# A change to a kernel

A Trainium2 kernel in raw Bass. Each change is traced through the code before it is run; then its result is given, and at the end why.

## The inputs

From the reference program:

~~~python
D_MODEL = 1024
BATCH = 1
SEQ = 512
DEPTH = 2
DEC_BATCH = 1
DEC_SEQ = 32
PAST_LEN = 1024
CHUNK = 64
N_EVEN = (DEPTH + 1) // 2
N_ODD = DEPTH // 2
EPS = 1e-6
A_CHUNK = 128
A_WIDTH = D_MODEL // 2
A_HEADS = 4
A_GROUP = A_WIDTH // A_HEADS
B_HEAD_DIM = 64
B_Q_HEADS = (D_MODEL // 2) // B_HEAD_DIM
B_KV_HEADS = 2
B_GROUPS = B_Q_HEADS // B_KV_HEADS
B_WINDOW = 128
B_WIN_CHUNKS = B_WINDOW // CHUNK
B_QW = B_Q_HEADS * B_HEAD_DIM
B_KW = B_KV_HEADS * B_HEAD_DIM
ROPE_DIMS = B_HEAD_DIM // 4
ROPE_THETA = 500000.0
AB_IN = 2 * A_WIDTH + B_QW + 2 * B_KW
AB_OUT = A_WIDTH + B_QW
C_WINDOWS = (2, 4, 8, 16)
C_GROUPS = len(C_WINDOWS)
C_GROUP = D_MODEL // C_GROUPS
C_HIST = max(C_WINDOWS) - 1
D_FF = -(-8 * D_MODEL // (3 * 256)) * 256
kernel_name = 'hybrid_streaming_encoder_step'
_drawn_inputs = setup_inputs
def setup_inputs(seed: int = 0) -> dict:
    key = jax.random.key(seed)
    ks = jax.random.split(key, 18)
    f32 = jnp.float32
    nrm = lambda k, shape, s: jax.random.normal(k, shape, f32) * s
    return {
        'x_prompt': nrm(ks[0], (BATCH, SEQ, D_MODEL), 1.0),
        'x_sample': nrm(ks[1], (DEC_BATCH, DEC_SEQ, D_MODEL), 1.0),
        'cache_b_k': nrm(ks[2], (N_EVEN, DEC_BATCH, B_WINDOW, B_KV_HEADS, B_HEAD_DIM), 1.0),
        'cache_b_v': nrm(ks[3], (N_EVEN, DEC_BATCH, B_WINDOW, B_KV_HEADS, B_HEAD_DIM), 1.0),
        'state_c_pool': nrm(ks[4], (N_ODD, DEC_BATCH, C_HIST, D_MODEL), 1.0),
        'norm_g': 1.0 + nrm(ks[5], (DEPTH, 4, D_MODEL), 0.05),
        'ab_w_in': nrm(ks[6], (N_EVEN, D_MODEL, AB_IN), D_MODEL ** -0.5),
        'a_ln_g': 1.0 + nrm(ks[7], (N_EVEN, A_WIDTH), 0.05),
        'a_ln_b': nrm(ks[8], (N_EVEN, A_WIDTH), 0.02),
        'a_ws': nrm(ks[9], (N_EVEN, A_HEADS, A_CHUNK, A_CHUNK), A_CHUNK ** -0.5),
        'a_bs': 1.0 + nrm(ks[10], (N_EVEN, A_HEADS, A_CHUNK), 0.05),
        'b_sinks': nrm(ks[11], (N_EVEN, B_Q_HEADS), 0.5),
        'ab_w_out': nrm(ks[12], (N_EVEN, AB_OUT, D_MODEL), AB_OUT ** -0.5),
        'c_w': nrm(ks[13], (N_ODD, C_GROUPS, C_GROUP, C_GROUP), C_GROUP ** -0.5),
        'c_scale': 1.0 + nrm(ks[14], (N_ODD, D_MODEL), 0.05),
        'ffn_w_in': nrm(ks[15], (DEPTH, D_MODEL, 2 * D_FF), D_MODEL ** -0.5),
        'ffn_w_out': nrm(ks[16], (DEPTH, D_FF, D_MODEL), D_FF ** -0.5),
    }
def setup_inputs(seed=0):
    import zlib
    import numpy as np
    out = dict(_drawn_inputs(seed))
    spreads = {}
    factors = {'a_ln_b': 2.956, 'b_sinks': 8.0}
    for name, (base, spread) in spreads.items():
        noise = np.random.default_rng([zlib.crc32(name.encode()), seed]).standard_normal(out[name].shape)
        drawn = base * np.exp(spread * noise) if base else spread * noise
        out[name] = __import__('jax').numpy.asarray(drawn.astype(out[name].dtype))
    for name, factor in factors.items():
        out[name] = (out[name] * factor).astype(out[name].dtype)
    return out
~~~

## The kernel

This version passes the check below. Parts that the changes do not touch are left out, as marked.

~~~python
from contextlib import ExitStack
import concourse.bass as bass
import numpy as np
from concourse import mybir
F32 = mybir.dt.float32
F32R = mybir.dt.float32r
ACT = mybir.ActivationFunctionType
ALU = mybir.AluOpType
AX = mybir.AxisListType
P = 128
D = 1024
KC = D // P
SEQ, DEC, PAST = 512, 32, 1024
TOK = SEQ + DEC
# ... lines 15 to 17 left out
CHUNK = 64
NCH = SEQ // CHUNK
HD = 64
AW = 512
AH = 4
NQ, NKV = 8, 2
# ... lines 24 to 29 left out
SCALE = HD ** -0.5
TILES = [(t * P, P) for t in range(SEQ // P)] + [(SEQ, DEC)]
NT = len(TILES)
EXT = HIST + SEQ + HIST + DEC
EXP, EXS = HIST, 2 * HIST + SEQ
# ... lines 35 to 42 stand in the diff
U_FO = (U_FI[0] + 2 * FC, U_FI[1] + 2 * FC)
U_C = U_FO[0] + 4 * KC
U_END = U_FO[1] + 4 * KC
NRAW, NSPLIT = 2, 4
# ... lines 47 to 54 left out
def unit_dmas(m):
    if U_IN + 6 <= m < U_IN + 10:
# ... lines 57 to 73 left out
def build(nc, x_prompt, x_sample, cache_k, cache_v, state, norm_g, ab_w_in, ln_g, ln_b, a_ws, a_bs, b_sinks,
          ab_w_out, c_w, c_scale, ffn_w_in, ffn_w_out, constants,
          y_p, y_s, bk_p, bv_p, cp_p, bk_s, bv_s, cp_s, av_s):
    with ExitStack() as ctx:
        def sb(name, shape, dt=F32, scope=ctx):
            return scope.enter_context(nc.sbuf_tensor(name, shape, dt))
        def sem(name):
            return ctx.enter_context(nc.semaphore(name))
        ps = ctx.enter_context(nc.psum_tensor("ps", [P, 8 * 512], F32))
        def flat(b, c0, n, p=P):
            return ps[0:p, b * 512 + c0:b * 512 + c0 + n]
        def pair(b):
            return ps[:, b * 512:(b + 2) * 512].rearrange("p (b n) -> p b n", b=2)[:, :, 0:HALF]
        def halves(ap):
            return ap.rearrange("p (b n) -> p b n", b=2)
        h = sb("h", [P, KC, TOK])
        xhi = sb("xhi", [P, KC, TOK], F32R)
        with ExitStack() as used:
            xlo = sb("xlo", [P, KC, TOK], F32R, used)
# ... lines 93 to 97 left out
        r_pre = sb("r_pre", [P, TOK])
        acc_post = sb("acc_post", [P, TOK])
        acc_pre = sb("acc_pre", [P, TOK])
        tmp = sb("tmp", [P, 2, TOK])
        tmp2 = sb("tmp2", [P, 2, TOK])
        ident = sb("ident", [P, P])
# ... lines 104 to 106 left out
        rstd = sb("rstd", [P, NT])
# ... lines 108 to 110 left out
        def gain(layer, j, k):
            c = (layer * 4 + j) * KC + k
            return gains[:, c:c + 1]
        def scale_c(k):
            return gains[:, 64 + k:65 + k]
        with ExitStack() as ab:
# ... lines 117 to 119 left out
            u_raw = ab_sb("u_raw", [P, AH, TOK])
            gated = ab_sb("gated", [P, AH, TOK])
            va = ab_sb("va", [P, NT, AW])
            ln_gb = ab_sb("ln_gb", [P, 2, AW])
            bs_b = ab_sb("bs_b", [P, AH, P])
            cossin = ab_sb("cossin", [P, 2, TOK])
            q_r = ab_sb("q_r", [P, 4 * TOK])
            k_r = ab_sb("k_r", [P, TOK])
            v_t = ab_sb("v_t", [P, 4, P])
            v_even = ab_sb("v_even", [P, 4, P])
            v_s = ab_sb("v_s", [P, P])
            k_s = ab_sb("k_s", [P, P])
            wm_t = ab_sb("wm_t", [P, AH, P])
# ... lines 133 to 149 left out
        with ExitStack() as first:
            x_tok = sb("x_tok", [P, NT, D], F32, first)
            gain_rows = sb("gain_rows", [72, P], F32, first)
            ws = sb("ws", [P, AH, P], F32, first)
            k_cache = sb("k_cache", [CHUNK, P], F32, first)
# ... lines 155 to 168 left out
        w_loaded = [sem(f"w_loaded{i}") for i in range(NRAW)]
        w_hi, w_lo, w_used = sem("w_hi"), sem("w_lo"), sem("w_used")
        x_loaded = [sem(f"x_loaded{i}") for i in range(NT)]
        ident_loaded, gains_loaded, rope_loaded = sem("ident_loaded"), sem("gains_loaded"), sem("rope_loaded")
        ws_loaded, bs_loaded, ln_loaded = sem("ws_loaded"), sem("bs_loaded"), sem("ln_loaded")
        sinks_loaded, kc_loaded, vc_loaded = sem("sinks_loaded"), sem("kc_loaded"), sem("vc_loaded")
        hist_loaded, inverse_loaded = sem("hist_loaded"), sem("inverse_loaded")
        set_up, set_sample, set_stats, set_gaps = sem("set_up"), sem("set_sample"), sem("set_stats"), sem("set_gaps")
        gains_turned, gains_ready = sem("gains_turned"), sem("gains_ready")
        x_turned, h_first, x_squared = sem("x_turned"), sem("h_first"), sem("x_squared")
        ws_turned, wm_ready, kc_turned, kc_ready = sem("ws_turned"), sem("wm_ready"), sem("kc_turned"), sem("kc_ready")
        sum_ready, rms_ready, rstd_ready = sem("sum_ready"), sem("rms_ready"), sem("rstd_ready")
        rstd_spread, r_ready = sem("rstd_spread"), sem("r_ready")
        z_evacuated, acc_zeroed, acc_added = sem("z_evacuated"), sem("acc_zeroed"), sem("acc_added")
        z_scaled, h_added, h_squared, pre_added = sem("z_scaled"), sem("h_added"), sem("h_squared"), sem("pre_added")
        normed, x_hi, x_lo = sem("normed"), sem("x_hi"), sem("x_lo")
        va_gelu, va_stats, va_bn, ln_rms_ready = sem("va_gelu"), sem("va_stats"), sem("va_bn"), sem("ln_rms_ready")
        ln_rstd_ready, va_normed, va_scaled, va_ready = sem("ln_rstd_ready"), sem("va_normed"), sem("va_scaled"), sem("va_ready")
        v_evacuated, rope_swapped, rope_sined, rope_cosined = sem("v_evacuated"), sem("rope_swapped"), sem("rope_sined"), sem("rope_cosined")
        rope_done, k_s_ready, k_turned, k_out_ready = sem("rope_done"), sem("k_s_ready"), sem("k_turned"), sem("k_out_ready")
        gate_done, gate_biased, sinks_ready = sem("gate_done"), sem("gate_biased"), sem("sinks_ready")
        scored, s_masked, topped, peaked = sem("scored"), sem("s_masked"), sem("topped"), sem("peaked")
        shifted, sink_shifted, exp_done, summed = sem("shifted"), sem("sink_shifted"), sem("exp_done"), sem("summed")
# ... lines 192 to 197 stand in the diff
        dif_early, dif_ready, win_read = sem("dif_early"), sem("dif_ready"), sem("win_read")
        pool_first = sem("pool_first")
        y_turned, y_ready_act, y_ready_dve = sem("y_turned"), sem("y_ready_act"), sem("y_ready_dve")
        y_stored, out_stored = sem("y_stored"), sem("out_stored")
# ... lines 202 to 286 left out
        def _(pe):
# ... lines 288 to 303 left out
            def spread(n):
                pe.wait_ge(rstd_ready, n + 1)
                for t, (t0, w) in enumerate(TILES):
                    if n == 0:
                        lhs, rhs = rstd[0:w, t:t + 1].broadcast_to([w, P]), ident[0:w, 0:w]
                    else:
                        lhs, rhs = rstd[:, t:t + 1].broadcast_to([P, P]), ident[:, P - w:P]
                    mm = pe.matmul(flat(6, P + t0, w), lhs, rhs, start=True, stop=True)
                mm.then_inc(rstd_spread, 1)
            pe.wait_ge(ident_loaded, 16)
            pe.wait_ge(gains_loaded, 32)
            pe.transpose(flat(7, 0, 72), gain_rows[:, :], ident[0:72, 0:72]).then_inc(gains_turned, 1)
            for k in range(KC):
                if k >= 4:
                    pe.wait_ge(h_first, k - 3)
                if k == 3:
                    pe.wait_ge(gains_ready, 1)
                for t, (t0, n) in enumerate(TILES):
                    if k == 0:
# ... lines 323 to 339 stand in the diff
                pe.wait_ge(w_lo, m + 1)
                pe.wait_ge(x_lo, 2 * j + 2)
                for t, (t0, n) in enumerate(TILES):
                    for c in range(2):
                        k = 2 * j + c
                        mm = product(flat(t, 0, AW, n), xhi[:, k, t0:t0 + n], xlo[:, k, t0:t0 + n],
# ... lines 346 to 351 stand in the diff
            for t, (t0, n) in enumerate(TILES):
                if t == NT - 1:
                    pe.wait_ge(va_gelu, NT)
                out = flat(5, t * P, P) if t < NT - 1 else flat(4, 0, P, n)
                for k in range(KC):
                    mm = product(out, xhi[:, k, t0:t0 + n], xlo[:, k, t0:t0 + n],
                                 whi[:, s, k * P:(k + 1) * P], wlo[:, s, k * P:(k + 1) * P], k == 0, k == KC - 1)
            mm.then_inc(w_used, 1)
# ... lines 360 to 367 stand in the diff
                    mm = both_halves(bank, m, k, xhi, xlo, k, k == 0, k == KC - 1)
                mm.then_inc(w_used, 1)
            pe.wait_ge(va_ready, NT)
            for a in range(AH):
# ... lines 372 to 376 left out
                for t, (t0, n) in enumerate(TILES):
                    mm = pe.matmul(flat(bank, t0, n), va[0:n, t, a * P:(a + 1) * P], wm_t[0:n, a, 0:n],
# ... lines 379 to 383 left out
            pe.transpose(flat(5, P, P, DEC), k_r[:, SEQ:TOK], ident[:, :]).then_inc(k_turned, 1)
            def scores(c):
# ... lines 386 to 393 left out
                if c == NCH:
                    pe.wait_ge(k_s_ready, 1)
                    pe.wait_ge(kc_ready, 1)
# ... lines 397 to 399 left out
                else:
                    for g in range(NKV):
                        r = slice(g * HD, (g + 1) * HD)
                        for j in range(2):
# ... lines 404 to 411 left out
                            if c:
                                mm = pe.matmul(flat(bank + g, col + CHUNK, CHUNK), lhs, k_r[r, (c - 1) * CHUNK:c * CHUNK],
                                               start=True, stop=True)
                mm.then_inc(scored, 1)
            def turn_probs(c):
# ... lines 417 to 421 left out
                w = CHUNK if c == 0 else P
                for j in range(2 if c == NCH else 4):
                    mm = pe.transpose(flat(6, j * P, P, w), s_sb[:, c % 2, j * P:j * P + w], ident[:, :])
                mm.then_inc(p_turned, 1)
            def weigh_values(c):
                pe.wait_ge(p_t_ready, c + 1)
# ... lines 428 to 434 stand in the diff
                w = CHUNK if c == 0 else P
                for g in range(NKV):
                    cols = slice(g * HD, (g + 1) * HD)
                    v = v_s[:, cols] if c == NCH else v_t[:, c // 2, cols] if c % 2 else v_even[0:w, c // 2, cols]
# ... lines 439 to 442 left out
            def u_step(n):
                t, k = divmod(n, KC)
                m = U_IN + 10 + t
                if k == 0:
# ... lines 447 to 449 left out
                    else:
                        pe.wait_ge(u_evacuated, t)
                mm = both_halves(0, m, k, xhi, xlo, k, k == 0, k == KC - 1)
                if k == KC - 1:
                    mm.then_inc(w_used, 1)
# ... lines 455 to 463 left out
            def mixer_out(m, j, i, first):
# ... lines 465 to 471 left out
                mm.then_inc(w_used, 1)
# ... lines 473 to 477 left out
            def ffn_layer(layer, n_post):
                base = U_FI[layer]
                xb = 8 * (2 * layer + 1)
                for k in range(KC):
                    pe.wait_ge(x_lo, xb + k + 1)
                    for j in range(3):
# ... lines 484 to 486 left out
                        if k == KC - 1:
                            mm.then_inc(w_used, 1)
# ... lines 489 to 492 left out
                pe.wait_ge(r_ready, n_post + 2)
                for k in range(KC):
                    mm = both_halves(6, base + 3, k, xhi, xlo, k, k == 0, k == KC - 1)
                mm.then_inc(w_used, 1)
                with pe.Fori(1, FC // 2) as i:
                    for j in range(4):
# ... lines 499 to 503 left out
                        mm.then_inc(w_used, 1)
                pe.wait_ge(gu_scaled, FC * (layer + 1))
                base = U_FO[layer]
                with pe.Fori(0, KC // 2) as i:
                    for d in range(2):
                        pe.wait_ge(z_evacuated, i * 2 + (8 * (2 * layer + 1) + d - 1))
                        for j, (a, b) in enumerate(PIECES):
# ... lines 511 to 515 left out
                            mm.then_inc(w_used, 1)
# ... lines 517 to 535 left out
            for e in range(2 * len(GROUPS)):
# ... lines 537 to 540 left out
                if o == 0:
                    pe.wait_ge(w_lo, m + 1)
                    pe.wait_ge(x_lo, 16 + 2 * (j + 1))
# ... lines 544 to 556 left out
                if o:
                    mm.then_inc(w_used, 1)
# ... lines 559 to 564 left out
            for k in range(KC):
                pe.wait_ge(h_added, 24 + k + 1)
                if k == 0:
                    pe.wait_ge(r_ready, 8)
# ... lines 569 to 577 left out
        def _(act):
            def hi_part(m, i=0, step=0):
                if step:
                    act.wait_ge(w_loaded[m % NRAW], i * (16 * step // NRAW) + loaded(m))
                    act.wait_ge(w_used, i * step + (m - NSPLIT + 1))
                else:
                    act.wait_ge(w_loaded[m % NRAW], loaded(m))
                    if m >= NSPLIT:
                        act.wait_ge(w_used, m - NSPLIT + 1)
                n = unit_columns(m)
                act.activation(whi[:, m % NSPLIT, 0:n], raw[:, m % NRAW, 0:n], ACT.Copy).then_inc(w_hi, 1)
            def root(n):
# ... lines 590 to 595 left out
                act.activation(rms[:, :], src, ACT.Sqrt, scale=1.0 / D, bias=eps[:, :]).then_inc(rms_ready, 1)
            def keep_spread(n, dst):
                act.wait_ge(rstd_spread, n + 1)
                act.activation(dst[:, :], flat(6, P, TOK), ACT.Copy).then_inc(r_ready, 1)
            def warm(func):
                act.activation(warmed[:, :], eps[:, :], func)
            act.dma_start(ident[:, :], constants[:, 0:P]).then_inc(ident_loaded, 16)
            act.dma_start(gain_rows[0:64, :], norm_g.rearrange("l j (k p) -> (l j k) p", p=P)).then_inc(gains_loaded, 16)
            act.dma_start(gain_rows[64:72, :], c_scale[0].rearrange("(k p) -> k p", p=P)).then_inc(gains_loaded, 16)
            act.dma_start(ws[:, :, :], a_ws[0].rearrange("h i j -> i h j")).then_inc(ws_loaded, 16)
            act.dma_start(k_cache[:, :], cache_k[0, 0, WIN - CHUNK:WIN].rearrange("t g d -> t (g d)")).then_inc(kc_loaded, 16)
            act.dma_start(v_s[CHUNK:P, :], cache_v[0, 0, WIN - CHUNK:WIN].rearrange("t g d -> t (g d)")).then_inc(vc_loaded, 16)
            act.dma_start(cossin[:, :, :], constants[:, P:P + 2 * TOK].rearrange("p (a n) -> p a n", a=2)).then_inc(rope_loaded, 16)
            act.dma_start(ln_gb[:, 0, :], ln_g[0].partition_broadcast(P)).then_inc(ln_loaded, 16)
            act.dma_start(ln_gb[:, 1, :], ln_b[0].partition_broadcast(P)).then_inc(ln_loaded, 16)
            act.dma_start(bs_b[:, :, :].rearrange("p h i -> p (h i)"),
                          a_bs[0].rearrange("h i -> (h i)").partition_broadcast(P)).then_inc(bs_loaded, 16)
            act.dma_start(sinks[:, :], b_sinks[0].partition_broadcast(P)).then_inc(sinks_loaded, 16)
# ... lines 614 to 649 stand in the diff
            act.activation(k_out[:, 0, :], flat(5, 0, P), ACT.Copy)
            act.activation(k_out[0:DEC, 1, :], flat(5, P, P, DEC), ACT.Copy).then_inc(k_out_ready, 1)
            def exps(c):
                w = CHUNK if c == 0 else P
# ... lines 654 to 658 left out
            def keep_turned(c):
# ... lines 660 to 662 left out
                w = CHUNK if c == 0 else P
                n = (2 if c == NCH else 4) * P
                act.activation(p_t[0:w, 0:n], flat(6, 0, n, w), ACT.Copy).then_inc(p_t_ready, 1)
            def attended(c):
                n = DEC if c == NCH else CHUNK
                return slice(c * CHUNK, c * CHUNK + n), flat(7, 0, 4 * n).rearrange("p (t q) -> p t q", t=4)
            def attended_hi(c):
# ... lines 670 to 701 stand in the diff
                act.activation(yhi[:, t, :], gated[:, t, :], ACT.Copy).then_inc(ya_hi, 1)
            def evacuate_z(s, n, chunk, i, step, bank, used, scale=1.0):
                act.wait_ge(w_used, i * (4 * step) + used) if step else act.wait_ge(w_used, used)
                act.activation(halves(z[:, bass.ds(i * step + chunk, 1), :].rearrange("p o n -> p (o n)"))
                               if step else halves(z[:, chunk, :]), pair(bank), ACT.Copy, scale=scale)
                if step:
                    act.wait_ge(acc_added, i * step + (8 * s + n - 1))
                elif 8 * s + n >= 2:
                    act.wait_ge(acc_added, 8 * s + n - 1)
                act.activation(halves(tmp2[:, n % 2, :]), pair(bank), ACT.Square, scale=scale).then_inc(z_evacuated, 1)
            for d in range(KC):
                evacuate_z(0, d, d, 0, 0, OUT_BANKS[d % 4], U_OUT + d + 1)
                if d < KC - 1:
                    hi_part(U_OUT + 4 + d)
            def residual(s, split, late):
# ... lines 717 to 719 left out
                for k in range(KC):
                    act.wait_ge(h_added, 8 * s + k + 1)
                    if split is not None:
                        act.activation(xhi[:, k, :], h[:, k, :], ACT.Copy, scale=split(k)).then_inc(x_hi, 1)
# ... lines 724 to 731 left out
            def ffn_layer(layer, n_post):
# ... lines 733 to 737 left out
                def tiles_pair(i, following, i2, step2):
                    for f in range(2):
                        act.wait_ge(gu_scaled, i * 2 + (FC * layer + f + 1))
                        act.activation(tmp2[:, 0, :], tmp[:, 0, :], ACT.Silu).then_inc(silu_done, 1)
                        hi_part(following + 2 * f, i2, step2)
                        act.wait_ge(m_ready, i * 2 + (FC * layer + f + 1))
                        act.activation(mhi[:, bass.ds(i * 2 + f, 1), :].rearrange("p o n -> p (o n)"), tmp2[:, 1, :],
                                       ACT.Copy).then_inc(m_hi, 1)
# ... lines 746 to 764 left out
                def evacuate_z_loop(s, d, i, bank, used):
                    act.wait_ge(w_used, i * 8 + used)
                    act.activation(halves(z[:, bass.ds(i * 2 + d, 1), :].rearrange("p o n -> p (o n)")), pair(bank), ACT.Copy)
                    act.wait_ge(acc_added, i * 2 + (8 * s + d - 1))
                    act.activation(halves(tmp2[:, d, :]), pair(bank), ACT.Square).then_inc(z_evacuated, 1)
# ... lines 770 to 772 left out
            residual(0, lambda k: gain(0, 2, k), U_OUT + 11)
            ffn_layer(0, 1)
            residual(1, None, U_C + 3)
            act.wait_ge(hist_turned, 1)
            act.activation(ext[:, :, EXS - HIST:EXS], flat(0, 0, P).rearrange("p (k n) -> p k n", k=KC)[:, :, 0:HIST],
                           ACT.Copy).then_inc(hist_ready, 1)
            root(4)
            keep_spread(4, r_pre)
            for n, k in enumerate(POOL_ORDER):
                act.wait_ge(normed, KC + n + 1)
                g = gain(1, 0, k)
                act.activation(ext[:, k, EXP:EXP + SEQ], tmp[:, n % 2, 0:SEQ], ACT.Copy, scale=g)
                act.activation(ext[:, k, EXS:EXT], tmp[:, n % 2, SEQ:TOK], ACT.Copy, scale=g).then_inc(ext_ready, 1)
            act.wait_ge(ext_turned, 1)
            act.activation(pool_out[:, 0, :], flat(2, 0, D, HIST), ACT.Copy)
            act.activation(pool_out[:, 1, :], flat(4, 0, D, HIST), ACT.Copy).then_inc(pool_out_ready, 1)
            for j, g in enumerate(GROUPS):
                act.wait_ge(dif_ready, j + 1)
                act.activation(xhi[:, 2 * g:2 * g + 2, :], dif[:, j % 2, :, :], ACT.Copy).then_inc(x_hi, 2)
            for e in range(2 * len(GROUPS)):
                j, o = divmod(e, 2)
                c = 2 * GROUPS[j] + o
# ... lines 795 to 797 left out
                else:
                    act.wait_ge(w_used, U_C + j + 1)
                act.activation(halves(z_pool[:, c, :]), pair(bank), ACT.Copy, scale=scale_c(c))
                act.wait_ge(acc_added, 16 + e - 1)
                act.activation(halves(tmp2[:, e % 2, :]), pair(bank), ACT.Square, scale=scale_c(c)).then_inc(z_evacuated, 1)
# ... lines 803 to 808 left out
            keep_spread(7, r_post)
            for t, (t0, n) in enumerate(TILES):
                if t % 2 == 0:
                    act.wait_ge(y_turned, t + 1)
                    act.activation(y_tok[0:n, t, :], flat(0 if t == NT - 1 else 2 * t, 0, D, n), ACT.Copy)\
                        .then_inc(y_ready_act, 1)
        @block.vector
        def _(dve):
            def lo_part(m, i=0, step=0):
                dve.wait_ge(w_hi, i * step + (m + 1) if step else m + 1)
                s, n = m % NSPLIT, unit_columns(m)
                dve.tensor_tensor(wlo[:, s, 0:n], raw[:, m % NRAW, 0:n], whi[:, s, 0:n].bitcast(F32), ALU.subtract)\
                    .then_inc(w_lo, 1)
            def invert(n):
                dve.wait_ge(rms_ready, n + 1)
# ... lines 824 to 854 stand in the diff
            dve.tensor_copy(sink_p[CHUNK:P, :], sinks[CHUNK:P, 1:NQ:2])
            for a in range(4):
                op = dve.tensor_copy(sink_s[a * DEC:(a + 1) * DEC, :], sinks[a * DEC:(a + 1) * DEC, a:NQ:4])
            op.then_inc(sinks_ready, 1)
            for t, (t0, n) in enumerate(TILES):
                dve.wait_ge(va_gelu, t + 1)
                dve.bn_stats(stats[0:n, t, :], va[0:n, t, :]).then_inc(va_stats, 1)
            dve.wait_ge(set_stats, 1)
# ... lines 863 to 870 stand in the diff
            for t, (t0, n) in enumerate(TILES):
                dve.tensor_scalar(va[0:n, t, :], va[0:n, t, :], mean_var[0:n, t, 0:1], ln_rstd[0:n, t:t + 1],
                                  ALU.subtract, ALU.mult).then_inc(va_normed, 1)
            lo_part(7)
            half = ROPE // 2
            swap = [*range(half, ROPE), *range(half), *range(ROPE, 32)]
            def rope_parts(r):
                dve.wait_ge(w_used, U_IN + 6 + r)
                if r >= 2:
                    dve.wait_ge(rope_done, r - 1)
                elif r == 0:
                    dve.wait_ge(x_lo, KC)
                src = pair((6, 0, 2, 4, 6)[r])
                dve.stream_shuffle(halves(tmp[:, r % 2, :]), src, swap).then_inc(rope_swapped, 1)
                dve.tensor_tensor(halves(tmp2[:, r % 2, :]), src, halves(cossin[:, 0, :]), ALU.mult).then_inc(rope_cosined, 1)
            def rope_sum(r):
                dve.wait_ge(rope_sined, r + 1)
                dve.wait_ge(rope_cosined, r + 1)
                a, b = tmp[:, r % 2, :], tmp2[:, r % 2, :]
# ... lines 890 to 892 left out
                t = r - 1
                by_chunk = lambda ap: ap[:, 0:SEQ].rearrange("p (c q) -> p c q", c=NCH)
                dst = q_r[:, 0:4 * SEQ].rearrange("p (c t q) -> p c t q", c=NCH, t=4)[:, :, t, :]
                dve.tensor_tensor(dst, by_chunk(a), by_chunk(b), ALU.add)
# ... lines 897 to 903 stand in the diff
            def bias_gate(a):
                dve.wait_ge(gate_done, a + 1)
                bank = 2 * (a % 2)
                dve.tensor_tensor(gated[:, a, 0:SEQ].rearrange("p (n i) -> p n i", i=P),
                                  flat(bank, 0, SEQ).rearrange("p (n i) -> p n i", i=P),
                                  bs_b[:, a:a + 1, :].broadcast_to([P, SEQ // P, P]), ALU.add)
                dve.tensor_tensor(gated[:, a, SEQ:TOK], flat(bank, SEQ, DEC), bs_b[:, a, 0:DEC], ALU.add)\
                    .then_inc(gate_biased, 1)
            dve.wait_ge(bs_loaded, 16)
            for a in range(AH):
                bias_gate(a)
            lo_part(13)
            def shift(c):
                n, b = (2, c % 2) if c == NCH else (4, c % 2)
                w = CHUNK if c == 0 else P
# ... lines 919 to 923 left out
                scale = SCALE
# ... lines 925 to 927 left out
                if c == NCH:
                    for g in range(NKV):
                        dve.scalar_tensor_tensor(dst[:, g, :], srcs[g][:, 0, :], SCALE, mask_s[:, :],
                                                 ALU.mult, ALU.add).then_inc(s_masked, 1)
                    dve.wait_ge(s_masked, NKV)
                    srcs, scale = [dst[:, g:g + 1, :] for g in range(NKV)], 1.0
# ... lines 934 to 936 left out
                dve.scalar_tensor_tensor(peak[:, b, 0:n], top[:, b, 0:n], scale, sink, ALU.mult, ALU.max).then_inc(peaked, 1)
                dve.wait_ge(peaked, c + 1)
                for g in range(NKV):
                    part = slice(g * npg, (g + 1) * npg)
                    dve.scalar_tensor_tensor(dst[:, part, :], srcs[g], scale,
                                             peak[:, b, part].unsqueeze(2).broadcast_to([P, npg, w]),
                                             ALU.mult, ALU.subtract).then_inc(shifted, 1)
                dve.tensor_tensor(sunk[:, b, 0:n], sink, peak[:, b, 0:n], ALU.subtract).then_inc(sink_shifted, 1)
            def denominator(c):
                n, b = (2, c % 2) if c == NCH else (4, c % 2)
                w = CHUNK if c == 0 else P
# ... lines 948 to 953 left out
                dve.reciprocal(rden[:, b, 0:n], den2[:, b, 0:n]).then_inc(rden_ready, 1)
            def attended_lo(c):
                n = DEC if c == NCH else CHUNK
# ... lines 957 to 977 stand in the diff
                dve.tensor_tensor(ylo[:, t, :], gated[:, t, :], yhi[:, t, :].bitcast(F32), ALU.subtract).then_inc(ya_lo, 1)
            def add_squares(s, n, slot, i=0, step=0):
                if step:
# ... lines 981 to 988 left out
            for d in range(KC):
                if d < KC - 1:
                    lo_part(U_OUT + 4 + d)
                add_squares(0, d, d % 2)
            def residual(s, layer, post, split, late):
                invert(2 * s + 1)
                dve.wait_ge(r_ready, 2 * s + 2)
                def lo(k):
                    dve.wait_ge(x_hi, split[0] + k + 1)
                    dve.scalar_tensor_tensor(xlo[:, k, :], h[:, k, :], split[1](k), xhi[:, k, :].bitcast(F32),
                                             ALU.mult, ALU.subtract).then_inc(x_lo, 1)
                for k in range(KC):
                    if 8 * s + k >= 2:
                        dve.wait_ge(h_added, 8 * s + k - 1)
                    dve.tensor_tensor(tmp[:, k % 2, :], (z_pool if s == 2 else z)[:, k, :], r_post[:, :], ALU.mult).then_inc(z_scaled, 1)
# ... lines 1004 to 1006 left out
                    dve.scalar_tensor_tensor(h[:, k, :], tmp[:, k % 2, :], gain(layer, post, k), h[:, k, :],
                                             ALU.mult, ALU.add).then_inc(h_added, 1)
# ... lines 1009 to 1012 left out
            def ffn_layer(layer, n_post):
                invert(n_post + 1)
                dve.wait_ge(r_ready, n_post + 2)
# ... lines 1016 to 1018 left out
                def tiles_pair(i, following, i2, step2, looped):
                    for f in range(2):
# ... lines 1021 to 1023 left out
                        dve.wait_ge(w_used, i * 4 + (base + 2 * f + 2))
                        dve.wait_ge(m_lo, at(0))
                        dve.tensor_tensor(halves(tmp[:, 0, :]), gate, r, ALU.mult)
                        dve.tensor_tensor(halves(tmp[:, 1, :]), up, r, ALU.mult).then_inc(gu_scaled, 1)
                        lo_part(following + 2 * f, i2, step2)
                        dve.wait_ge(silu_done, at(1))
                        dve.tensor_tensor(tmp2[:, 1, :], tmp2[:, 0, :], tmp[:, 1, :], ALU.mult).then_inc(m_ready, 1)
# ... lines 1031 to 1053 left out
            residual(0, 0, 1, (8, lambda k: gain(0, 2, k)), U_OUT + 11)
# ... lines 1055 to 1057 left out
            dve.wait_ge(r_ready, 5)
            for n, k in enumerate(POOL_ORDER):
                if n >= 2:
                    dve.wait_ge(ext_ready, n - 1)
                normalise(n, k)
            windows_dve = 0
            dve.wait_ge(hist_ready, 1)
            dve.wait_ge(ext_zeroed, 1)
            dve.wait_ge(inverse_loaded, 16)
            pool_count = 0
# ... lines 1068 to 1080 stand in the diff
                        src, lead = dst, 2 * lead
                    dve.wait_ge(win_dve, windows_dve)
                    total = src
                else:
# ... lines 1085 to 1087 left out
                if j >= 2:
                    dve.wait_ge(x_hi, 16 + 2 * (j - 1))
                out = dif[:, j % 2, :, :]
                dve.tensor_tensor(early[:, :, :], total[:, :, EXP:EXP + 16],
                                  inverse[:, g:g + 1, :].broadcast_to([P, 2, 16]), ALU.mult).then_inc(dif_early, 1)
                dve.scalar_tensor_tensor(out[:, :, 16:SEQ], total[:, :, EXP + 16:EXP + SEQ], 1.0 / w,
                                         ext[:, pairs, EXP + 16:EXP + SEQ], ALU.mult, ALU.subtract)
                dve.scalar_tensor_tensor(out[:, :, SEQ:TOK], total[:, :, EXS:EXT], 1.0 / w,
                                         ext[:, pairs, EXS:EXT], ALU.mult, ALU.subtract).then_inc(win_read, 1)
                dve.wait_ge(dif_early, j + 1)
                dve.tensor_tensor(out[:, :, 0:16], early[:, :, :], ext[:, pairs, EXP:EXP + 16], ALU.subtract)\
                    .then_inc(dif_ready, 1)
                dve.wait_ge(x_hi, 16 + 2 * (j + 1))
                dve.wait_ge(dif_ready, j + 1)
                dve.tensor_tensor(xlo[:, pairs, :], out, xhi[:, pairs, :].bitcast(F32), ALU.subtract).then_inc(x_lo, 2)
# ... lines 1103 to 1114 left out
        def _(pool):
# ... lines 1116 to 1118 left out
            pool.memset(k_s[:, DEC:CHUNK], 0.0)
            pool.memset(mask_s[:, 0:DEC], 0.0)
            pool.memset(mask_s[:, CHUNK:P], 0.0)
            pool.memset(mask_s[:, DEC:CHUNK], MASKED).then_inc(set_sample, 1)
# ... lines 1123 to 1125 left out
            for t, (t0, n) in enumerate(TILES):
                pool.wait_ge(va_normed, t + 1)
                pool.tensor_tensor(va[0:n, t, :], va[0:n, t, :], ln_gb[0:n, 0, :], ALU.mult).then_inc(va_scaled, 1)
            for t, (t0, n) in enumerate(TILES):
                pool.wait_ge(va_scaled, t + 1)
# ... lines 1131 to 1139 stand in the diff
                if r == 1:
                    pool.wait_ge(rope_done, 1)
                    pool.tensor_copy(k_s[:, 0:DEC], k_r[:, SEQ:TOK]).then_inc(k_s_ready, 1)
            pool.wait_ge(k_out_ready, 1)
            pool.dma_start(bk_p[0, 0].rearrange("t g d -> t (g d)"), k_out[:, 0, :]).then_inc(out_stored, 16)
            pool.dma_start(bk_s[0, 0].rearrange("t g d -> t (g d)"), k_out[0:DEC, 1, :]).then_inc(out_stored, 16)
            for c in range(NCH + 1):
                n, b = (2, c % 2) if c == NCH else (4, c % 2)
                w = CHUNK if c == 0 else P
                p = s_sb[:, b, 0:n * P].rearrange("p (c s) -> p c s", c=n)[:, :, 0:w]
                pool.wait_ge(rden_ready, c + 1)
                pool.tensor_tensor(p, p, rden[:, b, 0:n].unsqueeze(2).broadcast_to([P, n, w]), ALU.mult).then_inc(p_ready, 1)
            for t in range(AH):
                pool.wait_ge(u_gelu, t + 1)
                pool.wait_ge(gate_biased, t + 1)
                pool.tensor_tensor(gated[:, t, :], gated[:, t, :], u_raw[:, t, :], ALU.mult).then_inc(ya_ready, 1)
# ... lines 1156 to 1167 left out
            pool.wait_ge(w_used, U_FO[0] + 4 * KC)
            pool.dma_start(hist[:, :], state[0, 0]).then_inc(hist_loaded, 16)
            pool.dma_start(inverse[:, :, :].rearrange("p g n -> p (g n)"), constants[:, P + 2 * TOK:]).then_inc(inverse_loaded, 16)
            pool.memset(ext[:, :, 0:HIST], 0.0).then_inc(ext_zeroed, 1)
            zero_sum(3)
            add_squares(1)
# ... lines 1174 to 1188 stand in the diff
                    src, lead = dst, 2 * lead
            pool.wait_ge(pool_out_ready, 1)
            pool.dma_start(cp_p[0, 0], pool_out[:, 0, :]).then_inc(out_stored, 16)
            pool.dma_start(cp_s[0, 0], pool_out[:, 1, :]).then_inc(out_stored, 16)
# ... lines 1193 to 1197 left out
_OUTS = [(1, SEQ, D), (1, DEC, D), (1, 1, WIN, NKV, HD), (1, 1, WIN, NKV, HD), (1, 1, HIST, D),
         (1, 1, DEC, NKV, HD), (1, 1, DEC, NKV, HD), (1, 1, HIST, D), (1, 1, DEC, AH, P)]
# ... lines 1200 to 1215 left out
~~~

## The check

Each version is built for the chip and then run in the instruction-level simulator with its race detector on. The run must end, and the outputs must be finite and agree with the reference within bounds. A version can fail by a data race, a semaphore race, a deadlock, NaN or inf, wrong values, a read of memory that it has not written, or a refusal by the build. The simulator fills memory that was never written with NaN and refuses most reads of bytes that still belong to an earlier tile.

## Change 1, to the kernel above

~~~diff
--- before.py
+++ after.py
@@ -35,8 +35,8 @@
 PIECES = ((0, 6), (6, 12), (12, 17), (17, 22))
 MIXER_STORES = (5, 7)
 OUT_BANKS = (2, 4, 6, 0)
-GROUPS = (1, 0, 2, 3)
-POOL_ORDER = (4, 5, 6, 7, 2, 3, 0, 1)
+GROUPS = (1, 0, 3, 2)
+POOL_ORDER = (4, 5, 2, 3, 0, 1, 6, 7)
 U_IN = 0
 U_OUT = U_IN + 14
 U_FI = (U_OUT + 8, U_OUT + 8 + 2 * FC + 4 * KC + 4)
@@ -192,6 +192,7 @@
         den_ready, rden_ready, p_ready = sem("den_ready"), sem("rden_ready"), sem("p_ready")
         p_turned, p_t_ready, pv_done, att_hi, att_lo = sem("p_turned"), sem("p_t_ready"), sem("pv_done"), sem("att_hi"), sem("att_lo")
         u_evacuated, u_gelu, ya_ready, ya_hi, ya_lo = sem("u_evacuated"), sem("u_gelu"), sem("ya_ready"), sem("ya_hi"), sem("ya_lo")
+        v_ready, rope_scaled = sem("v_ready"), sem("rope_scaled")
         gu_scaled, silu_done, m_ready, m_hi, m_lo = sem("gu_scaled"), sem("silu_done"), sem("m_ready"), sem("m_hi"), sem("m_lo")
         ext_zeroed, hist_turned, hist_ready, ext_ready = sem("ext_zeroed"), sem("hist_turned"), sem("hist_ready"), sem("ext_ready")
         ext_turned, pool_out_ready, win_dve, win_pool = sem("ext_turned"), sem("pool_out_ready"), sem("win_dve"), sem("win_pool")
@@ -323,17 +324,7 @@
                         pe.wait_ge(x_loaded[t], 16)
                     mm = pe.transpose(flat(2 * (k % 4), t0, n), x_tok[0:n, t, k * P:(k + 1) * P], ident[0:n, 0:n])
                 mm.then_inc(x_turned, 1)
-            pe.wait_ge(ws_loaded, 16)
-            pe.wait_ge(h_first, 5)
-            for a in range(AH):
-                mm = pe.transpose(flat(0, a * P, P), ws[:, a, :], ident[:, :])
-            mm.then_inc(ws_turned, 1)
-            pe.wait_ge(kc_loaded, 16)
-            pe.transpose(flat(1, 0, CHUNK), k_cache[:, :], ident[0:CHUNK, 0:CHUNK]).then_inc(kc_turned, 1)
-            pe.wait_ge(h_first, KC)
-            spread(0)
-            pe.wait_ge(wm_ready, 1)
-            pe.wait_ge(kc_ready, 1)
+            pe.wait_ge(h_first, 7)
             for j in range(4):
                 m = U_IN + j
                 s = m % NSPLIT
@@ -346,6 +337,8 @@
                                      whi[:, s, c * AW:(c + 1) * AW], wlo[:, s, c * AW:(c + 1) * AW],
                                      k == 0, k == KC - 1)
                 mm.then_inc(w_used, 1)
+            pe.wait_ge(h_first, KC)
+            spread(0)
             m = U_IN + 4
             s = m % NSPLIT
             pe.wait_ge(w_lo, m + 1)
@@ -360,8 +353,19 @@
             for r, bank in enumerate((6, 0, 2, 4, 6)):
                 m = U_IN + 5 + r
                 pe.wait_ge(w_lo, m + 1)
+                if r == 0:
+                    pe.wait_ge(r_ready, 1)
+                if r == 2:
+                    pe.wait_ge(v_evacuated, 2)
+                    pe.wait_ge(ws_loaded, 16)
+                    for a in range(AH):
+                        mm = pe.transpose(flat(4, a * P, P), ws[:, a, :], ident[:, :])
+                    mm.then_inc(ws_turned, 1)
+                    pe.wait_ge(kc_loaded, 16)
+                    pe.transpose(flat(5, 0, CHUNK), k_cache[:, :], ident[0:CHUNK, 0:CHUNK]).then_inc(kc_turned, 1)
                 if r == 3:
-                    pe.wait_ge(v_evacuated, 4)
+                    pe.wait_ge(wm_ready, 1)
+                    pe.wait_ge(kc_ready, 1)
                 if r == 4:
                     pe.wait_ge(rope_cosined, 1)
                 for k in range(KC):
@@ -428,7 +432,8 @@
                 if c >= 1:
                     pe.wait_ge(att_lo, c)
                 if c == 0:
-                    pe.wait_ge(v_evacuated, 4)
+                    pe.wait_ge(v_ready, 2)
+                    pe.wait_ge(v_evacuated, 2)
                 if c == NCH:
                     pe.wait_ge(vc_loaded, 16)
                     pe.wait_ge(set_gaps, 1)
@@ -614,36 +619,35 @@
             act.wait_ge(set_up, 1)
             act.wait_ge(gains_turned, 1)
             act.activation(gains[:, :], flat(7, 0, 72), ACT.Copy).then_inc(gains_ready, 1)
+            act.wait_ge(gains_ready, 1)
+            for k in range(KC):
+                if k in (2, 5):
+                    hi_part(k // 3)
+                act.wait_ge(h_first, k + 1)
+                act.activation(xhi[:, k, :], h[:, k, :], ACT.Copy, scale=gain(0, 0, k)).then_inc(x_hi, 1)
             for t, (t0, n) in enumerate(TILES):
                 act.wait_ge(x_loaded[t], 16)
                 if t:
                     act.wait_ge(x_squared, t)
                 act.activation(u_raw[0:n, 0:2, 0:512], x_tok[0:n, t, :].rearrange("p (a b) -> p a b", a=2), ACT.Square,
                                accum_out=ssq[0:n, t:t + 1]).then_inc(x_squared, 1)
+                if t in (0, 3):
+                    hi_part(2 + t // 3)
             root(0)
-            hi_part(0)
-            keep_spread(0, r_pre)
-            def hi_of_normed(phase, k, g):
-                act.wait_ge(normed, k + 1)
-                act.activation(xhi[:, k, :], tmp[:, k % 2, :], ACT.Copy, scale=g).then_inc(x_hi, 1)
-            for k in range(KC):
-                hi_of_normed(0, k, gain(0, 0, k))
-                if k in (0, 3, 5):
-                    hi_part((1, None, None, 2, None, 3)[k])
             hi_part(4)
+            act.wait_ge(rstd_ready, 1)
             act.wait_ge(w_used, 4)
             for t, (t0, n) in enumerate(TILES):
-                act.activation(va[0:n, t, :], flat(t, 0, AW, n), ACT.Gelu_apprx_tanh).then_inc(va_gelu, 1)
+                act.activation(va[0:n, t, :], flat(t, 0, AW, n), ACT.Gelu_apprx_tanh, scale=rstd[0:n, t:t + 1])\
+                    .then_inc(va_gelu, 1)
+            keep_spread(0, r_pre)
             for m in (5, 6, 7):
                 hi_part(m)
             act.wait_ge(va_bn, NT)
             act.activation(ln_rms[:, :], mean_var[:, :, 1], ACT.Sqrt, bias=eps[:, :]).then_inc(ln_rms_ready, 1)
-            act.wait_ge(w_used, 5)
-            bank5 = flat(5, 0, 512).rearrange("p (j n) -> p j n", j=4)
-            act.activation(v_t[:, :, :], bank5, ACT.Copy).then_inc(v_evacuated, 1)
-            act.activation(v_even[0:CHUNK, :, :], bank5[0:CHUNK], ACT.Copy).then_inc(v_evacuated, 1)
-            act.activation(v_even[CHUNK:P, 1:4, :], bank5[CHUNK:P, 0:3, :], ACT.Copy).then_inc(v_evacuated, 1)
-            act.activation(v_s[0:DEC, :], flat(4, 0, P, DEC), ACT.Copy).then_inc(v_evacuated, 1)
+            act.wait_ge(v_evacuated, 1)
+            act.activation(v_even[0:CHUNK, :, :], v_t[0:CHUNK, :, :], ACT.Copy).then_inc(v_ready, 1)
+            act.activation(v_even[CHUNK:P, 1:4, :], v_t[CHUNK:P, 0:3, :], ACT.Copy).then_inc(v_ready, 1)
             for m in range(8, 14):
                 hi_part(m)
             act.wait_ge(k_turned, 1)
@@ -670,32 +674,25 @@
                 act.wait_ge(pv_done, c + 1)
                 cols, src = attended(c)
                 act.activation(yhi[:, 4:8, cols], src, ACT.Copy).then_inc(att_hi, 1)
-            def evacuate_u(t, func):
-                act.wait_ge(w_used, U_IN + 11 + t)
-                mm = act.activation(halves(u_raw[:, t, :]), pair(0), func)
-                mm.then_inc(u_evacuated, 1)
             for i in range(NCH + 3):
                 if i <= NCH:
                     exps(i)
                 if i == 2:
-                    evacuate_u(0, ACT.Copy)
                     hi_part(14)
                 if i == 5:
-                    evacuate_u(1, ACT.Copy)
                     hi_part(15)
                 if i == 7:
-                    evacuate_u(2, ACT.Copy)
                     hi_part(16)
                 if 1 <= i <= NCH + 1:
                     keep_turned(i - 1)
                 if i >= 2:
                     attended_hi(i - 2)
                 if i == NCH + 1:
-                    act.wait_ge(u_evacuated, 3)
                     for t in range(3):
+                        act.wait_ge(u_evacuated, t + 1)
                         act.activation(u_raw[:, t, :], u_raw[:, t, :], ACT.Gelu_apprx_tanh).then_inc(u_gelu, 1)
-            act.wait_ge(w_used, U_IN + 14)
-            act.activation(halves(u_raw[:, 3, :]), pair(0), ACT.Gelu_apprx_tanh).then_inc(u_gelu, 1)
+            act.wait_ge(u_evacuated, 4)
+            act.activation(u_raw[:, 3, :], u_raw[:, 3, :], ACT.Gelu_apprx_tanh).then_inc(u_gelu, 1)
             hi_part(17)
             for t in range(AH):
                 act.wait_ge(ya_ready, t + 1)
@@ -824,31 +821,21 @@
                 dve.reciprocal(rstd[:, :], rms[:, :]).then_inc(rstd_ready, 1)
             dve.memset(wm_t[CHUNK:P, :, 0:CHUNK], 0.0)
             dve.memset(v_s[DEC:CHUNK, :], 0.0).then_inc(set_gaps, 1)
-            for k in range(KC):
-                dve.wait_ge(x_turned, k + 1)
-                dve.tensor_copy(h[:, k, :], flat(2 * (k % 4), 0, TOK)).then_inc(h_first, 1)
+            for k in range(KC + 1):
+                if k < KC:
+                    dve.wait_ge(x_turned, k + 1)
+                    dve.tensor_copy(h[:, k, :], flat(2 * (k % 4), 0, TOK)).then_inc(h_first, 1)
+                if k >= 1:
+                    dve.wait_ge(x_hi, k)
+                    dve.scalar_tensor_tensor(xlo[:, k - 1, :], h[:, k - 1, :], gain(0, 0, k - 1),
+                                             xhi[:, k - 1, :].bitcast(F32), ALU.mult, ALU.subtract).then_inc(x_lo, 1)
+                if k in (2, 5):
+                    lo_part(k // 3)
+            lo_part(2)
+            lo_part(3)
             invert(0)
-            lo_part(0)
-            dve.wait_ge(ws_turned, 1)
-            turned = flat(0, 0, 512).rearrange("p (h i) -> p h i", h=AH)
-            dve.tensor_copy(wm_t[0:CHUNK, :, :], turned[0:CHUNK])
-            dve.tensor_copy(wm_t[CHUNK:P, :, CHUNK:P], turned[CHUNK:P, :, CHUNK:P]).then_inc(wm_ready, 1)
-            dve.wait_ge(kc_turned, 1)
-            dve.tensor_copy(k_s[:, CHUNK:P], flat(1, 0, CHUNK)).then_inc(kc_ready, 1)
             def normalise(n, k):
                 dve.tensor_tensor(tmp[:, n % 2, :], h[:, k, :], r_pre[:, :], ALU.mult).then_inc(normed, 1)
-            dve.wait_ge(r_ready, 1)
-            for k in range(KC + 1):
-                if k < KC:
-                    if k >= 2:
-                        dve.wait_ge(x_lo, k - 1)
-                    normalise(k, k)
-                if k >= 1:
-                    dve.wait_ge(x_hi, k)
-                    dve.scalar_tensor_tensor(xlo[:, k - 1, :], tmp[:, (k - 1) % 2, :], gain(0, 0, k - 1),
-                                             xhi[:, k - 1, :].bitcast(F32), ALU.mult, ALU.subtract).then_inc(x_lo, 1)
-                if k in (1, 4, 6):
-                    lo_part({1: 1, 4: 2, 6: 3}[k])
             lo_part(4)
             dve.wait_ge(sinks_loaded, 16)
             dve.tensor_copy(sink_p[0:CHUNK, :], sinks[0:CHUNK, 0:NQ:2])
@@ -863,8 +850,12 @@
             for t, (t0, n) in enumerate(TILES):
                 dve.wait_ge(va_stats, t + 1)
                 dve.bn_aggr(mean_var[0:n, t, :], stats[0:n, t, :]).then_inc(va_bn, 1)
-            for m in (5, 6):
-                lo_part(m)
+            lo_part(5)
+            dve.wait_ge(w_used, 5)
+            dve.tensor_tensor(v_t[:, :, :], flat(5, 0, 512).rearrange("p (j n) -> p j n", j=4),
+                              rstd[:, 0:4].unsqueeze(2).broadcast_to([P, 4, P]), ALU.mult).then_inc(v_evacuated, 1)
+            dve.tensor_scalar(v_s[0:DEC, :], flat(4, 0, P, DEC), rstd[0:DEC, 4:5], None, ALU.mult).then_inc(v_evacuated, 1)
+            lo_part(6)
             dve.wait_ge(ln_rms_ready, 1)
             dve.reciprocal(ln_rstd[:, :], ln_rms[:, :]).then_inc(ln_rstd_ready, 1)
             dve.wait_ge(ln_rstd_ready, 1)
@@ -897,7 +888,18 @@
                 dve.tensor_tensor(q_r[:, 4 * SEQ + t * DEC:4 * SEQ + (t + 1) * DEC], a[:, SEQ:TOK], b[:, SEQ:TOK],
                                   ALU.add).then_inc(rope_done, 1)
             dve.wait_ge(rope_loaded, 16)
+            dve.wait_ge(r_ready, 1)
+            for a in range(2):
+                dve.tensor_tensor(cossin[:, a, :], cossin[:, a, :], r_pre[:, :], ALU.mult).then_inc(rope_scaled, 1)
+            dve.wait_ge(rope_scaled, 2)
             for r in range(5):
+                if r == 2:
+                    dve.wait_ge(ws_turned, 1)
+                    turned = flat(4, 0, 512).rearrange("p (h i) -> p h i", h=AH)
+                    dve.tensor_copy(wm_t[0:CHUNK, :, :], turned[0:CHUNK])
+                    dve.tensor_copy(wm_t[CHUNK:P, :, CHUNK:P], turned[CHUNK:P, :, CHUNK:P]).then_inc(wm_ready, 1)
+                    dve.wait_ge(kc_turned, 1)
+                    dve.tensor_copy(k_s[:, CHUNK:P], flat(5, 0, CHUNK)).then_inc(kc_ready, 1)
                 rope_parts(r)
                 lo_part(8 + r)
                 rope_sum(r)
@@ -957,21 +959,23 @@
                 cols, src = slice(c * CHUNK, c * CHUNK + n), flat(7, 0, 4 * n).rearrange("p (t q) -> p t q", t=4)
                 dve.wait_ge(att_hi, c + 1)
                 dve.tensor_tensor(ylo[:, 4:8, cols], src, yhi[:, 4:8, cols].bitcast(F32), ALU.subtract).then_inc(att_lo, 1)
+            def evacuate_u(t):
+                dve.wait_ge(w_used, U_IN + 11 + t)
+                dve.tensor_tensor(halves(u_raw[:, t, :]), pair(0), halves(r_pre[:, :]), ALU.mult).then_inc(u_evacuated, 1)
             dve.wait_ge(sinks_ready, 1)
             dve.wait_ge(set_sample, 1)
             for i in range(NCH + 3):
                 if i <= NCH:
                     shift(i)
-                if i == 2:
-                    lo_part(14)
-                if i == 5:
-                    lo_part(15)
-                if i == 7:
-                    lo_part(16)
+                if i in (2, 5, 7):
+                    t = (2, 5, 7).index(i)
+                    evacuate_u(t)
+                    lo_part(14 + t)
                 if i <= NCH:
                     denominator(i)
                 if i >= 2:
                     attended_lo(i - 2)
+            evacuate_u(3)
             lo_part(17)
             for t in range(AH):
                 dve.wait_ge(ya_hi, t + 1)
@@ -1068,13 +1072,16 @@
             for j, g in enumerate(GROUPS):
                 w = POOLS[g]
                 pairs = slice(2 * g, 2 * g + 2)
-                if g < 2:
+                if g != 2:
                     dve.wait_ge(ext_ready, max(POOL_ORDER.index(2 * g), POOL_ORDER.index(2 * g + 1)) + 1)
                     src, lead = ext[:, pairs, :], 1
                     for level in range(g + 1):
                         dst = win[0][level % 2][:, :, :]
                         if level:
                             dve.wait_ge(win_dve, windows_dve)
+                        elif j:
+                            dve.wait_ge(win_read, j)
+                            dve.wait_ge(dif_early, j)
                         dve.tensor_tensor(dst[:, :, 2 * lead - 1:EXT], src[:, :, 2 * lead - 1:EXT],
                                           src[:, :, lead - 1:EXT - lead], ALU.add).then_inc(win_dve, 1)
                         windows_dve += 1
@@ -1131,9 +1138,10 @@
                 pool.tensor_tensor(va[0:n, t, :], va[0:n, t, :], ln_gb[0:n, 1, :], ALU.add).then_inc(va_ready, 1)
             pool.wait_ge(va_ready, NT)
             pool.dma_start(av_s[0, 0].rearrange("t h c -> t (h c)"), va[0:DEC, NT - 1, :]).then_inc(out_stored, 16)
-            pool.wait_ge(v_evacuated, 4)
+            pool.wait_ge(v_evacuated, 2)
             pool.dma_start(bv_p[0, 0].rearrange("t g d -> t (g d)"), v_t[:, 3, :]).then_inc(out_stored, 16)
             pool.dma_start(bv_s[0, 0].rearrange("t g d -> t (g d)"), v_s[0:DEC, :]).then_inc(out_stored, 16)
+            pool.wait_ge(rope_scaled, 2)
             for r in range(5):
                 pool.wait_ge(rope_swapped, r + 1)
                 pool.tensor_tensor(tmp[:, r % 2, :], tmp[:, r % 2, :], cossin[:, 1, :], ALU.mult).then_inc(rope_sined, 1)
@@ -1174,15 +1182,13 @@
             done = 0
             pool.wait_ge(hist_ready, 1)
             pool.wait_ge(ext_zeroed, 1)
-            for g in (2, 3):
+            for g in (2,):
                 pool.wait_ge(ext_ready, max(POOL_ORDER.index(2 * g), POOL_ORDER.index(2 * g + 1)) + 1)
                 src, lead = ext[:, 2 * g:2 * g + 2, :], 1
                 for level in range(g + 1):
                     dst = win[1][level % 2][:, :, :]
                     if level:
                         pool.wait_ge(win_pool, done)
-                    if g == 3 and level == 0:
-                        pool.wait_ge(win_read, GROUPS.index(2) + 1)
                     pool.tensor_tensor(dst[:, :, 2 * lead - 1:EXT], src[:, :, 2 * lead - 1:EXT],
                                        src[:, :, lead - 1:EXT - lead], ALU.add).then_inc(win_pool, 1)
                     done += 1
~~~

### Trace

1. The diff, hunk by hunk.
   - Constants: `GROUPS` becomes (1,0,3,2) and `POOL_ORDER` becomes (4,5,2,3,0,1,6,7).
   - Semaphores: `v_ready` and `rope_scaled` are added.
   - PE start: the ws and k_cache transposes leave banks 0 and 1, the wait becomes `h_first` 7, and `spread(0)` moves behind units 0 to 3.
   - PE rope units: r=0 waits `r_ready`, r=2 transposes into banks 4 and 5, r=3 waits `wm_ready` and `kc_ready`. `weigh_values` waits `v_ready`.
   - ACT: xhi comes from raw h, `hi_of_normed` goes, gelu takes `scale=rstd`, v_even is copied from v_t, and evacuate_u leaves.
   - DVE: h, xlo and lo_part are interleaved, the normalise loop goes, v_t and v_s are scaled by rstd, cossin is scaled by r_pre, the wm and k_s copies move, and `evacuate_u` arrives.
   - DVE pool windows: g=3 moves to DVE with waits on `win_read` and `dif_early`.
   - Pool: `v_evacuated` 2, `rope_scaled` 2, and only g=2 remains.

2. Arithmetic of the delayed norm. xhi+xlo now holds h·gain, so every product lacks the per-token factor. va gets it from `scale=rstd[0:n, t:t + 1]`, v_t from `rstd[:, 0:4]`, v_s from column 4. q and k get it through cos and sin multiplied by r_pre, and u through `pair(0)` times r_pre. The cached v_s rows 64..127 are untouched. All consumers are covered, so the values agree.

3. Is PSUM free for units 0 to 3? They write banks 0..4. The x transposes use pairs 0,2,4,6,0,2,4,6 for k=0..7. `h_first` 7 means k=0..6 are copied out, which frees banks 0..5, while k=7 lives in 6 and 7. `spread(0)` writes banks 6 and 7 after `h_first` KC. Unit 5 (r=0, pair 6) waits `r_ready` 1, so ACT has read the spread. Closed.

4. Banks 4 and 5 at r=2. Unit 4 left v in bank 5 and the v sample in bank 4. DVE reads both and raises `v_evacuated` to 2, which PE awaits before the ws transposes. The bank 5 transpose may run while DVE reads bank 4, which is another bank. r=3 writes pair 4 only after `wm_ready` and `kc_ready`. Closed. Which tensor reuses the `first` scope lies in left-out lines, so no finding rests on it.

5. Start-up order for deadlock. ACT does xhi 0 and 1, then hi_part(0), xhi 2..4, hi_part(1), xhi 5..7. DVE at k=2 waits `x_hi` 2, then `w_hi` 1; at k=5 it waits `x_hi` 5, then `w_hi` 2. Both are supplied. Squares with hi_part(2) and (3) follow, then root(0), and hi_part(4) waits `w_used` 1. PE unit 0 needs `w_lo` 1 and `x_lo` 2, both supplied. DVE then runs lo_part(2), lo_part(3) and invert(0), so `rstd_ready` 1 comes and gelu proceeds. No cycle here.

6. Middle of the weight stream. PE unit 4 needs `w_lo` 5 and `va_gelu` 5. DVE waits `w_used` 5 before v_t, then does lo_part(6). ACT hi_part(5..7) need `w_used` 2..4, and hi_part(8) needs 5. At r=2 DVE waits `ws_turned`; PE got there with `w_lo` 8 from lo_part(7) and `v_evacuated` 2. Closed.

7. Same-engine reads on DVE. The Trainium skill's VectorE page warns that DRAIN does not make a read after write safe. xlo k-1 reads h k-1, written by DVE; `x_hi` k comes from ACT after `h_first` k, so the chain orders it. rstd before v_t is ordered through `rstd_ready`, ACT, `va_gelu`. The scaled cossin is followed by `dve.wait_ge(rope_scaled, 2)`, and Pool waits the same.

8. v and u hand-over. ACT waits `v_evacuated` 1, which only the v_t write can supply first, then gives `v_ready` 2, awaited by PE. `u_evacuated` reaches 1..3 in the loop and 4 after it; ACT waits t+1 and then 4 before gelu in place. PE's u_step waits `u_evacuated` t for bank 0. Ordered.

9. Pool windows. g=1 leaves its total in win[0][1], g=0 in win[0][0], g=3 (levels 0..3) in win[0][1]. Level 0 of j=1 and j=2 waits `win_read` j and `dif_early` j, and later levels wait `win_dve`. Pool's g=2 raises `win_pool` by 3. ext waits are 4, 6 and 8 on DVE and 2 on Pool. Sound as windows.

10. Semaphores of removed blocks: who raises `normed`? Its printed increment is in `normalise`: `...r_pre[:, :], ALU.mult).then_inc(normed, 1)`. Before the change, the first norm called it for k=0..7 and left `normed` at 8. The pool norm then called it for n=0..7, giving 9..16. The ACT pool loop says `act.wait_ge(normed, KC + n + 1)`, that is 9 at n=0, which matches the old count exactly.

11. After the change, is that base of 8 still supplied? The first-norm loop with `normalise(k, k)` is deleted; its replacement increments `h_first`, `x_lo` and, through `lo_part`, `w_lo` only. Only the definition stays. The ACT line with `KC + n + 1` is outside every hunk and unchanged. Could a left-out line add the 8? Such increments would have existed before too, and the old count of 8 plus them would have let ACT read tmp before `normalise` wrote it, in a version that passes. So `normed` is 0 on reaching the pool norm.

12. Run it by hand. DVE n=0: no wait, `normed` 1. n=1: no wait, `normed` 2. n=2: `dve.wait_ge(ext_ready, n - 1)` needs `ext_ready` 1. ACT n=0 needs `normed` 9 before its first ext copy, which alone leads to `ext_ready` 1. `normed` stays at 2 and `ext_ready` at 0. Even all eight calls would reach only 8, below 9. Pool also waits `ext_ready` 2 for ever.

13. Weighing. The early reordering, banks and scaling close. The lost eight increments of `normed` stop ACT and DVE against each other on every schedule, at the start of the layer 1 pool mixer. No certain earlier fault was found. The forecast is a deadlock.

Verdict before the run: it deadlocks (chance of passing: 2 in 100).

### Result

The version deadlocked.

~~~text
DeadlockException: Deadlock detected!
simulate(): machine quiescent with 58 timeline(s) still parked — deadlock:
  core 0 I-2550: parked on SemWait { wait: SyncWait { sync_type: semaphore, id: 199, ant_name: Some("ext_ready"), wait_mode: sem_ge_imm, wait_value: Some(8), wait_reg: None }, receive_overhead_ns: 29 }
  core 0 I-4032: parked on SemWai
~~~

## Trying a fix

Steps 10 to 12 found this fault. The message's `ext_ready` wait for 8 is starved because ACT asks `normed` for 9 while it stands at 2; that wait likely belongs to a left-out line. The message is cut at I-4032. No other printed line waits on `normed`.

~~~diff
--- before.py
+++ after.py
@@ -777,5 +777,5 @@
             keep_spread(4, r_pre)
             for n, k in enumerate(POOL_ORDER):
-                act.wait_ge(normed, KC + n + 1)
+                act.wait_ge(normed, n + 1)
                 g = gain(1, 0, k)
                 act.activation(ext[:, k, EXP:EXP + SEQ], tmp[:, n % 2, 0:SEQ], ACT.Copy, scale=g)
~~~

`normed` now counts only the pool norm, so ACT's wait for n + 1 is met by call n, still before it reads `tmp`. `ext_ready` then releases DVE's next call. The increments come from one engine in order, so no semaphore race is expected. The new risk lies in what the deadlock hid: the reordered window groups, whose weight order, total selection and Pool wait partly stand in left-out lines. The printed window waits look sound. Chance of passing: 86 in 100.

The patched version passed the check.

The pass confirms that the wait's stale offset was the whole of what stopped this version. It does not show which line owns the wait for 8; the try placed it in left-out lines, as a marked guess. The patched version was not run on a chip. The patch cures the fault: each ACT read of `tmp` now waits for the `normalise` that fills it. It adds no order and gives up no part of change 1.

## Why change 1 failed

The rule comes from the code: a `wait_ge` whose value the increments still reachable cannot meet never ends. Before the change, the eight `normalise(k, k)` calls of the first norm supplied the base `KC` in ACT's wait.

A chip would hang too (not run): the Trainium skill's page on debugging hangs lists an unsatisfiable set of semaphore waits as a cause.

The trace in hindsight. The forecast was right, by the real cause, and steps 10 to 12 decided it. Step 11 reasons about left-out lines, and the pass of the patched version fits it: no earlier `normed` increment was needed. The same pass shows that the banks, scaling and moved windows of steps 2 to 9 satisfy the checker; for the chip it settles nothing. Step 9's `ext_ready` wait for g=3 asks for the same value as the message, but by step 12 DVE never reaches that wait, so the message does not report it.

To carry over. When a change deletes one of several phases that raise a shared counting semaphore, list every later wait on it, on all engines, and subtract the deleted increments from offsets such as `KC + n + 1`.
